# A change to a kernel

A Trainium2 kernel in raw Bass. Each change is traced through the code before it is run; then its result is given, and at the end why.

## The inputs

From the reference program:

~~~python
D_MODEL = 1024
BATCH = 1
SEQ = 2048
DEPTH = 2
MIX_WIDTH = D_MODEL
BRANCH = MIX_WIDTH // 2
GLA_HEADS = 4
GLA_DK = BRANCH // 2 // GLA_HEADS
GLA_DV = BRANCH // GLA_HEADS
GLA_RANK = 16
GLA_TAU = 16.0
GLA_CHUNK = 64
SGU_GROUPS = 4
SGU_CHUNK = 128
SGU_CH = BRANCH // SGU_GROUPS
RET_HEADS = 4
RET_DK = BRANCH // 2 // RET_HEADS
RET_DV = BRANCH // RET_HEADS
RET_CHUNK = 128
ROPE_BASE = 10000.0
POOL_WINDOWS = (2, 4, 8, 16)
POOL_CH = BRANCH // len(POOL_WINDOWS)
DN_ALPHA = (2 * DEPTH) ** 0.25
DN_BETA = (8 * DEPTH) ** -0.25
LN_EPS = 1e-5
EVEN_SIZES = (GLA_HEADS * GLA_DK, GLA_HEADS * GLA_DK, BRANCH, BRANCH, GLA_RANK,
              BRANCH, BRANCH, BRANCH)
ODD_SIZES = (RET_HEADS * RET_DK, RET_HEADS * RET_DK, BRANCH, BRANCH,
             BRANCH, BRANCH)
DEPTH_2 = 1
H_A = 4
DK_A = 128
DV_A = 128
W_A = H_A * DV_A
CONV_W = 4
CHUNK = 64
H_B = 4
R_KV = 128
DV_B = 128
W_B = H_B * DV_B
H_IDX = 8
D_IDX = 64
TOPK_MAX = 256
Q_BLOCK = 128
N_BUCKETS = 32
def setup_inputs(seed=0):
    out = dict(first_inputs(seed))
    for name, value in second_inputs(seed + 1).items():
        if name != "x":
            out[name + "_2"] = value
    return out
def setup_inputs(seed=0):
    import zlib
    import numpy as np
    out = dict(_drawn_inputs(seed))
    spreads = {}
    factors = {'l0_w_a2': 3.321,
     'l0_b_a': 7.945,
     'l0_gla_norm_g': 3.48,
     'l0_sgu_ln_g': 8.0,
     'l0_sgu_ln_b': 8.0,
     'l0_b_s': 5.332,
     'l1_ret_norm_g': 3.554,
     'l1_pool_scale': 7.653,
     'b_ada_2': 4.463,
     'g_gdn_2': 14.971,
     'g_kv_2': 8.0,
     'rel_bias_2': 5.045,
     'g_post_2': 3.889}
    for name, (base, spread) in spreads.items():
        noise = np.random.default_rng([zlib.crc32(name.encode()), seed]).standard_normal(out[name].shape)
        drawn = base * np.exp(spread * noise) if base else spread * noise
        out[name] = __import__('jax').numpy.asarray(drawn.astype(out[name].dtype))
    for name, factor in factors.items():
        out[name] = (out[name] * factor).astype(out[name].dtype)
    return out
~~~

## The kernel

This version passes the check below. Parts that the changes do not touch are left out, as marked.

~~~python
import math
from contextlib import ExitStack
import numpy as np
import concourse.bass as bass
from concourse import mybir
F32 = mybir.dt.float32
BF16 = mybir.dt.bfloat16
I32 = mybir.dt.int32
ALU = mybir.AluOpType
ACT = mybir.ActivationFunctionType
AX = mybir.AxisListType
P = 128
SEQ, D = 2048, 1024
# ... lines 14 to 28 left out
    def inc(self):
        return self.sem, 1
    def upto(self, i, k=None):
        return self.sem, i * self.per + (self.per if k is None else k) + self.first
# ... lines 33 to 49 left out
    def inc(self):
        self.count += 1
        return self.sem, 1
    def settle(self):
        self.eng.wait_ge(self.sem, self.count)
# ... lines 55 to 89 left out
class Turned:
    def __init__(self, sem, hT, stored):
        self.hT, self.stored, self.h_in = hT, stored, Signal(sem("s_h_in"))
    def load(self, eng, i):
        eng.dma_start(self.hT[:], self.stored[i]).then_inc(self.h_in.sem, 16)
# ... lines 95 to 119 left out
class Streamed:
# ... lines 121 to 206 left out
    def sum_rows(self, dve, r, k):
# ... lines 208 to 210 left out
        if k == 1:
            dve.wait_ge(*self.xsum.upto(r, 1))
            dve.tensor_tensor(self.s2, self.s1, self.a11, ALU.subtract).then_inc(*self.xsum.inc())
        if k == 2:
            dve.tensor_tensor(self.s3, self.a11, self.a21, ALU.subtract).then_inc(*self.xsum.inc())
        if k == 3:
            dve.wait_ge(*self.xsum.upto(r, 2))
            dve.tensor_tensor(self.s4, self.a12, self.s2, ALU.subtract).then_inc(*self.xsum.inc())
    def sum_weights(self, dve, r, q, g, k, start=False):
        n, t = 4 * r + g, g % 2
        if k == 0:
            dve.wait_ge(*self.weights(g, r, 0))
            dve.tensor_tensor(self.t1[t], self.w12[t], self.w11[t], ALU.subtract).then_inc(*self.wsum.inc())
        if k == 1:
# ... lines 225 to 228 left out
            dve.tensor_tensor(self.t2, self.w22[t], self.t1[t], ALU.subtract).then_inc(*self.wsum.inc())
        if k == 2:
# ... lines 231 to 233 left out
            dve.tensor_tensor(self.t3, self.t2, self.w11[t], ALU.subtract).then_inc(*self.wsum.inc())
        if k == 3:
            dve.wait_ge(*self.wsum.upto(n, 2))
            dve.wait_ge(*self.made.upto(n, 3))
            dve.tensor_tensor(self.t4[t], self.w21[t], self.t2, ALU.subtract).then_inc(*self.wsum.inc())
# ... lines 239 to 288 left out
EVEN_W = 3088
def even_layer(nc, x, ident_d, w_a2, b_a, gla_g, sgu_g, sgu_b, w_s, b_s, w_out, ln_g, ln_b, consts, x_next,
# ... lines 291 to 293 left out
    with ExitStack() as ctx:
        sem = ctx.enter_context(Semaphores(nc, "e_"))
        def sb(name, shape, dt=F32):
            return ctx.enter_context(nc.sbuf_tensor("e_" + name, shape, dt))
# ... lines 298 to 327 left out
        S = sb("S", [P, 2, P])
# ... lines 329 to 587 left out
        def _(dve):
# ... lines 589 to 611 left out
            def body(b):
# ... lines 613 to 618 left out
                dve.scalar_tensor_tensor(la[:], zk[:, 0:256], 0.0, lt[:], ALU.min, ALU.subtract).then_inc(*la_ready.inc())
# ... lines 620 to 661 left out
                for g in range(4):
                    dve.tensor_scalar(usv[u][:, 512 + g * P:512 + (g + 1) * P], usv[u][:, 512 + g * P:512 + (g + 1) * P], mv[:, g, 0:1],
                                      rs2[:, g:g + 1], ALU.subtract, ALU.mult)\
# ... lines 665 to 705 left out
                dve.tensor_scalar(cat[:], cat[:], lnmv[:, 0:1], lnrs[:, 0:1], ALU.subtract, ALU.mult)\
# ... lines 707 to 749 left out
ODD_W, ODD_TABLES, ADA_N = 2560, 21504, 3 * D // BLOCKS
# ... lines 751 to 753 left out
PI_B = float(np.float32(TWO_PI - PI_A) // np.float32(2 ** -20) * np.float32(2 ** -20))
PI_C = TWO_PI - PI_A - PI_B
ROUND = 1.5 * 2 ** 23
def odd_layer(nc, x, angles, c, w_ada, b_ada, ret_g, w_pool, pool_scale, w_out, ln_g, ln_b, consts, x_next, own, arena, xb,
# ... lines 758 to 760 left out
    with ExitStack() as ctx:
        sem = ctx.enter_context(Semaphores(nc, "o_"))
        def sb(name, shape, dt=F32):
            return ctx.enter_context(nc.sbuf_tensor("o_" + name, shape, dt))
# ... lines 765 to 803 left out
        S = sb("S", [P, 2, P])
# ... lines 805 to 825 left out
        gsig_ready, gate_ready, ones_ready = sig("gsig"), sig("gate"), sig("ones")
# ... lines 827 to 1071 left out
        def _(dve):
# ... lines 1073 to 1081 left out
            def reduce(dst, quarter, done, k):
                dve.tensor_scalar(rnd, ang[:], 1 / TWO_PI, quarter, ALU.mult, ALU.add).then_inc(*o.inc())
                o.settle()
                dve.tensor_scalar(rnd, rnd, ROUND, ROUND, ALU.add, ALU.subtract).then_inc(*o.inc())
# ... lines 1086 to 1110 left out
            def rotate(i, u, between):
# ... lines 1112 to 1120 left out
                dve.tensor_tensor(rot[:, :, 0:32], ra[:], rb[:], ALU.subtract).then_inc(*o.inc())
# ... lines 1122 to 1154 left out
            def gate_heads(i, u, to):
                dve.wait_ge(*rs_ready.upto(i))
                for h in range(4):
                    dve.tensor_scalar(to[:, h * P:(h + 1) * P], op[:, h * P:(h + 1) * P], mv[:, h, 0:1], rs[:, h:h + 1],
                                      ALU.subtract, ALU.mult).then_inc(*o.inc())
                o.settle()
                dve.tensor_tensor(to[:, 0:512], to[:, 0:512], gates[u][:, 0:512], ALU.mult).then_inc(*oc_ready.inc())
            def body(b):
# ... lines 1163 to 1242 left out
                dve.tensor_scalar(rows[:], rows[:], lnmv[:, 0:1], lnrs[:, 0:1], ALU.subtract, ALU.mult)\
# ... lines 1244 to 1255 left out
        def _(pool):
# ... lines 1257 to 1268 left out
            def gate(i, u, sigmoids):
                pool.wait_ge(*gsig_ready.upto(i))
                pool.tensor_tensor(gates[u], gates[u], sigmoids[:], ALU.mult).then_inc(*o.inc())
                o.settle()
                pool.tensor_tensor(gates[u][:, 0:512], gates[u][:, 0:512], ret_row[:], ALU.mult).then_inc(*o.inc())
                pool.tensor_tensor(gates[u][:, 512:1024], gates[u][:, 512:1024], scale_row[:], ALU.mult)\
                    .then_inc(*gate_ready.inc())
            def body(b):
                i, u = b.i, b.unit
                if not b.last:
# ... lines 1279 to 1283 left out
                    gate(i, u, gt)
                    if b.last_pair:
                        gate(i + 1, u + 1, gates_last)
# ... lines 1287 to 1301 left out
def delta_layer(nc, x, mod, conv_w, a_log, dt_bias, g_gdn, g_post, consts, gate_row,
                hT_out, oa_out, own, arena, xb, ident, hT, nxt):
    seg_d, big_d, lev_d = consts
    WA = DELTA_W
    with ExitStack() as ctx:
        sem = ctx.enter_context(Semaphores(nc, "d_"))
        def sb(name, shape, dt=F32):
            return ctx.enter_context(nc.sbuf_tensor("d_" + name, shape, dt))
# ... lines 1310 to 1366 left out
        S = sb("S", [P, 4, P])
# ... lines 1368 to 1418 left out
        def _(sp):
# ... lines 1420 to 1424 left out
            for i in range(3):
                sp.wait_ge(*hs_ready.upto(i))
                sp.dma_start(xb[:, i % 2, :], x[(i + 2) * P:(i + 3) * P, :]).then_inc(x_in[i % 2].sem, 16)
                if i < 2:
                    sp.wait_ge(*hT_ready.upto(i))
                    sp.dma_start(hT_out[i], hT[:]).then_inc(h_stored.sem, 16)
            def body(b):
# ... lines 1432 to 1446 left out
                if not b.last2:
                    sp.wait_ge(*hT_ready.upto(b.i + 2))
                    sp.dma_start(hT_out[b.i + 2], hT[:]).then_inc(h_stored.sem, 16)
# ... lines 1450 to 1458 left out
        def _(pe):
# ... lines 1460 to 1472 left out
            def project(i, n, halves=(0, 1)):
                c, t = (n // 4, n % 4) if n < 12 else (3 + (n - 12) // 2, n % 2)
                if t == 0 and 0 in halves:
# ... lines 1476 to 1479 left out
                if c < 3:
                    for k in range(4 * halves[0], 4 * halves[-1] + 4):
                        m = pe.matmul(bank[c % 2][:, t * P:(t + 1) * P], W_in[:, k, (4 * c + t) * P:(4 * c + t + 1) * P],
                                      hT[:, k * P:(k + 1) * P], start=(k == 0), stop=(k == KT - 1))
                else:
                    a = QKV + (c - 3) * ZH
                    for k in range(4 * t + 2 * halves[0], 4 * t + 2 * halves[-1] + 2):
                        m = pe.matmul(bank[c % 2][:, 0:ZH], hT[:, k * P:(k + 1) * P], W_in[:, k, a:a + ZH],
                                      start=(k == 0), stop=(k == KT - 1))
                if t == (3 if c < 3 else 1) and 1 in halves:
# ... lines 1490 to 1651 left out
        def _(act):
# ... lines 1653 to 1661 left out
            def norm_x(p):
                act.activation(hb[:], xb[:, p, :], ACT.Square, accum_out=xss[:]).then_inc(*o.inc())
# ... lines 1664 to 1667 left out
            def turn_h(i):
                act.wait_ge(h_stored.sem, 16 * i + 1)
                for half in range(2):
                    act.wait_ge(*hT_made.upto(i, half + 1))
                    act.activation(hT[:, half * 512:(half + 1) * 512], bank[half][:], ACT.Copy).then_inc(*hT_ready.inc())
# ... lines 1673 to 1829 left out
        def _(dve):
# ... lines 1831 to 1865 left out
            def decays(i):
                dve.wait_ge(*ge_ready.upto(i))
                dve.tensor_tensor(bg[:], bg[:], beta[:], ALU.mult).then_inc(*o.inc())
                dve.tensor_tensor(gcb[:], gc[:], nlb[:], ALU.subtract).then_inc(*o.inc())
# ... lines 1870 to 1873 left out
                for a in (0, DC):
                    dve.tensor_tensor(D2[a:a + DC], by_head[6][a:a + DC, :, a:a + DC], over_heads(big[a:a + DC, 1, :], 4), ALU.subtract)\
# ... lines 1876 to 1885 left out
            def normalise_qk(i):
                dve.wait_ge(*rs_ready.upto(i))
                dve.tensor_scalar_mul(rs[:, 0:4], rs[:, 0:4], float(P) ** -0.5).then_inc(*o.inc())
# ... lines 1889 to 1894 left out
            def mask_products(i):
# ... lines 1896 to 1901 left out
                dve.tensor_tensor(T[:], over_heads(eye, 4), T[:], ALU.subtract).then_inc(*T_ready.inc())
# ... lines 1903 to 1925 left out
            def body(b):
# ... lines 1927 to 1932 left out
                for s in range(5):
                    dve.wait_ge(*RX_made.upto(i, s + 1))
                    if s < 4:
                        dve.tensor_tensor(T[:], T[:], by_chunk[5], ALU.subtract).then_inc(*o.inc())
                    dve.tensor_tensor(R[:], R[:], by_chunk[3], ALU.subtract).then_inc(*join_ready.inc())
# ... lines 1938 to 1953 left out
                for n in range(2):
                    a = 64 * n
                    dve.wait_ge(*wS_made.upto(i, n + 1))
                    dve.tensor_tensor(vnew[a:a + 64], u[a:a + 64], by_head[2][a:a + 64], ALU.subtract).then_inc(*vnew_ready.inc())
# ... lines 1958 to 1965 left out
                if i == BLOCKS - 2:
                    dve.wait_ge(*nxt.tables())
                    dve.tensor_tensor(nxt.rb, nxt.rb, nxt.rb31, ALU.subtract).then_inc(*nxt.rb_ready.inc())
# ... lines 1969 to 2043 left out
TOPK = 256
N_BUCKETS = 32
WIDE = 512
ROUNDS = 14
EARLY_MIX = 6
HELD = BLOCKS - 3
FIRST_TOPK = TOPK // P
SHARES = ((1, 2), (2, 2), (2, 2), (3, 0))
FAR = 1e30
# ... lines 2053 to 2059 left out
    def upto(self, i, k=None):
        return self.sem, sum(self.counts[:i]) + (self.counts[i] if k is None else k)
class SparseIn:
    def __init__(self, sem, arena, ahead, h_first, rows, g_kv, rel_bias, consts, bias, late, bias_scratch):
        flip_d, late_d, onehot_d = consts
        self.ahead, self.W_in, self.h_first = ahead, ahead.W_in, h_first
        self.hT, self.second, self.bias, self.late, self.scratch = h_first.hT, rows[:, 0, :], bias, late, bias_scratch
# ... lines 2067 to 2101 left out
    def product(self, pe, banks, i, c, tiles):
        out_, source = banks[c % 2], self.second if i == 1 else self.hT
# ... lines 2104 to 2136 left out
    def keep(self, act, o, banks, i, c, eps, iqT=None):
# ... lines 2138 to 2141 left out
        elif c == 1:
# ... lines 2143 to 2147 left out
            act.activation(self.csq, self.ckv, ACT.Square, accum_out=self.css).then_inc(*self.proj_ready.inc())
# ... lines 2149 to 2166 left out
    def keep_rows(self, pool, i):
        pool.wait_ge(*self.cn_ready.upto(i))
        pool.tensor_copy(self.ckvr[:, i, :], self.cn).then_inc(*self.ckvr_ready.inc())
def key_chunks(i):
    return [(a, min(WIDE, (i + 1) * P - a)) for a in range(0, (i + 1) * P, WIDE)]
def score_order(i):
    pieces, order = key_chunks(i), []
    for first in range(0, len(pieces), 2):
        pair = pieces[first:first + 2]
        for turn in range(len(pair)):
            order += [(pair[(h + turn) % len(pair)], h) for h in range(IDX_HEADS)]
    return order
def sparse_layer(nc, x, w_uv, w_out, consts, gate_row, oa_in, out, own, rows, ident):
    iota_d, halves_d = consts
    with ExitStack() as ctx:
        sem = ctx.enter_context(Semaphores(nc, "s_"))
        def sb(name, shape, dt=F32):
            return ctx.enter_context(nc.sbuf_tensor("s_" + name, shape, dt))
        def sig(name, per=1):
            return Signal(sem(name), per)
        W_out = sb("w_out", [P, KT, D])
        ikT, ckvT, ckvr, qbT, z, catT, sgz, iw = own.ikT, own.ckvT, own.ckvr, own.qbT, own.z, own.catT, own.sgz, own.iw
        bias, late = own.bias, own.late
        pT = sb("pT", [P, 4, 4, P])
        Lg = sb("Lg", [P, 2, SEQ])
        acc = sb("acc", [P, SEQ])
        selb = sb("selb", [P, SEQ])
        passed = sb("passed", [P, SEQ], BF16)
        cat, xb = rows[:, 0, :], rows[:, 1, :]
        iqT = sb("iqT", [P, 4, P])
        iota = sb("iota", [P, 8])
        halves = sb("halves", [P, ROUNDS + 1])
        uv = sb("uv", [P, 4, P])
        ones = sb("ones", [P, 1])
        far = sb("far", [P, 1])
        eps = sb("eps", [P, 1])
        lo = sb("lo", [P, 1])
        hi = sb("hi", [P, 1])
        ahead = sb("ahead", [P, 1])
        mid = sb("mid", [P, 1])
        nmid = sb("nmid", [P, 1])
        excess = sb("excess", [P, 1])
        above = sb("above", [P, 1])
        few = sb("few", [P, 1])
        cnt = sb("cnt", [P, 1])
        equals = sb("equals", [P, 1])
        step = sb("step", [P, 1])
        steps = sb("steps", [P, ROUNDS + 1])
        nsteps = sb("nsteps", [P, ROUNDS + 1])
        best = sb("best", [P, 8])
        match = sb("match", [P, 8])
        thr = sb("thr", [P, 1])
        bad = sb("bad", [P, 2])
        nbad = sb("nbad", [1, 2], I32)
        mx = sb("mx", [P, 4])
        psum_ = sb("psums", [P, 4])
        prec = sb("prec", [P, 4])
        oT = sb("oT", [P, 4, P])
        mss = sb("mss", [P, 2])
        mrs = sb("mrs", [P, 1])
        squares = catT
        relu = Lg[:, 1, :].rearrange("p (n c) -> p n c", n=4)
        work, other = Lg[:, 0, :], pT[:].rearrange("p n b t -> p (n b t)")
        bank = [ctx.enter_context(nc.psum_tensor(f"s_ps{n}", [P, 512], F32)) for n in range(8)]
        by_head = [b[:].rearrange("p (h t) -> p h t", h=4) for b in bank]
        LG_BANKS, IDX_BANKS = (2, 3, 4), (2, 3, 5, 4)
        pieces = [len(key_chunks(i)) for i in range(BLOCKS)]
        scored = [8 * n if i >= FIRST_TOPK else 0 for i, n in enumerate(pieces)]
        loaded, wout_loaded = sig("loaded"), sig("w_out")
        x_in, oa_in_s, stored = sig("x_in"), sig("oa_in"), sig("stored")
        half_made, last_ready = sig("half_made"), sig("last_ready", 2)
        proj_ready, ckvr_ready, cT_ready = own.proj_ready, own.ckvr_ready, own.cT_ready
        idx_made, relu_ready, relu_used = (Varied(sem(n), scored) for n in ("idx_made", "relu", "relu_used"))
        found = [1 if i >= FIRST_TOPK else 0 for i in range(BLOCKS)]
        bad_ready, nbad_made, nbad_ready = (Varied(sem(n), found) for n in ("bad", "nbad_made", "nbad"))
        turn_act, turn_dve = (Varied(sem(n), [3 * f for f in found]) for n in ("turn_act", "turn_dve"))
        eps_ready, selb_ready = sig("eps"), sig("selb")
        chosen, selb_made = (Varied(sem(n), found) for n in ("chosen", "selb_made"))
        far_ready = sig("far")
        lg_made, lg_read, pt_made, pt_ready, pv_made = (
            Varied(sem(n), [4 * n for n in pieces]) for n in ("lg_made", "lg_read", "pt_made", "pt", "pv_made"))
        mx_ready, exp_ready = sig("mx", 4), sig("exp", 4)
        zsig_ready, gz_ready, oT_ready, uv_made, ob_ready = sig("zsig"), sig("gz"), sig("oT"), sig("uv_made"), sig("ob")
        catT_made, catT_ready, y_made, mss_ready, mrs_ready, mix_ready, out_ready = (
            sig("catT_made", 2), sig("catT", 2), sig("y_made"), sig("mss"), sig("mrs"), sig("mix"), sig("out_ready"))
        branch = sem("branch")
        orders = {n: sem("order_" + n) for n in ("act", "dve", "pool")}
        block = ctx.enter_context(nc.Block())
        small = [(iota[:], iota_d), (halves[:], halves_d), (uv[:], w_uv.rearrange("h r d -> r h d"))]
        NSMALL = 16 * len(small)
        @block.sync
        def _(sp):
            sp.dma_start(cat[:, 0:512], oa_in[0:P, :]).then_inc(oa_in_s.sem, 16)
            sp.dma_start(xb[:], x[0:P, :]).then_inc(x_in.sem, 16)
            with nc.allow_non_contiguous_dma(reason="small tables"):
                for dst, src in small:
                    sp.dma_start(dst, src).then_inc(loaded.sem, 16)
                sp.dma_start(W_out[:], w_out.rearrange("(k p) n -> p k n", p=P)).then_inc(wout_loaded.sem, 16)
            for i in range(BLOCKS):
                if i + 3 < BLOCKS:
                    sp.wait_ge(*proj_ready.upto(i + 2))
                    own.h_first.load(sp, i + 3)
                if i == HELD:
# ... lines 2270 to 2280 left out
                if i + 1 < BLOCKS and i != HELD:
# ... lines 2282 to 2286 left out
        def _(pe):
# ... lines 2288 to 2304 left out
            for i in range(BLOCKS):
# ... lines 2306 to 2340 left out
                for h in range(4):
                    if h == 0:
                        project(i + 2, 0, (0, 1, 2))
                        if i and i != HELD + 1:
                            pe.wait_ge(*mix_ready.upto(i - 1))
# ... lines 2346 to 2355 left out
                    if i == HELD + 1:
# ... lines 2357 to 2396 left out
                            o = 64 * (h % 2)
                            pe.matmul(bank[IDX_BANKS[m % 4]][:, 0:w], iqT[o:o + 64, h // 2, :], ikT[o:o + 64, a:a + w],
                                      start=True, stop=True).then_inc(*idx_made.inc())
                if i == HELD:
                    pe.wait_ge(*catT_ready.upto(i))
                else:
                    mix(i, 0, EARLY_MIX)
                if FIRST_TOPK <= i + 1 < BLOCKS:
                    pe.wait_ge(*cT_ready.upto(min(i + 2, BLOCKS - 1)))
                    pe.wait_ge(*bad_ready.upto(i + 1))
                    pe.matmul(bank[4][0:1, 0:2], ones[:], bad[:], start=True, stop=True).then_inc(*nbad_made.inc())
                scores = scored[i + 2] if i + 2 < BLOCKS else 0
                mixed = 2 * KT if i == HELD else EARLY_MIX
                if scores:
                    pe.wait_ge(*proj_ready.upto(i + 2, 2))
                    for n in range(0, scores, 4):
                        score(n, n + 4)
                        then = mix_goal(n + 4, scores)
                        mix(i, mixed, then)
                        mixed = max(mixed, then)
                mix(i, mixed, 2 * KT)
        @block.scalar
        def _(act):
            o = Order(act, orders["act"])
            act.preload_act_table_set(TABLES)
            def project(i, c):
                if i < BLOCKS:
                    own.keep(act, o, bank, i, c, eps, iqT)
            def copy_ckvT(i):
                if i < BLOCKS:
                    own.copy_latent(act, bank[4], i)
            def search(j, turn, k):
                n = sum(a + b for a, b in SHARES[:turn]) + SHARES[turn][0] + k
                if k == 0:
                    act.wait_ge(*turn_act.upto(j, turn + 1))
                o.settle()
                act.activation(passed[:, 0:(j + 1) * P], acc[:, 0:(j + 1) * P], ACT.Sign, bias=nmid[:, 0:1],
                               accum_out=excess[:]).then_inc(*o.inc())
                o.settle()
                act.activation(above[:], excess[:], ACT.Sign, bias=few[:, 0:1]).then_inc(*o.inc())
                o.settle()
                act.activation(nmid[:], above[:], ACT.Identity, scale=nsteps[:, n + 1:n + 2], bias=nmid[:, 0:1])\
                   .then_inc(*(turn_dve if k + 1 == SHARES[turn][1] else o).inc())
            def root_rows(i, at):
                if i < BLOCKS - 1:
                    act.wait_ge(*y_made.upto(i))
                for half in range(2):
                    if i == BLOCKS - 1:
                        act.wait_ge(*(y_made.upto(i) if half else half_made.upto(0)))
                    act.activation(Lg[:, 0, 0:512] if i == BLOCKS - 1 and not half else squares[:, half * 512:(half + 1) * 512], bank[at + half][:], ACT.Square,
                                   accum_out=mss[:, half:half + 1]).then_inc(*(mss_ready if half else o).inc())
                act.wait_ge(*mss_ready.upto(i))
                act.activation(mss[:, 0:1], mss[:, 0:1], ACT.Identity, bias=mss[:, 1:2]).then_inc(*o.inc())
                o.settle()
                act.activation(mrs[:], mss[:, 0:1], ACT.Ln, bias=eps[:, 0:1], scale=1.0 / D).then_inc(*o.inc())
                o.settle()
                act.activation(mrs[:], mrs[:], ACT.Exp, scale=-0.5).then_inc(*mrs_ready.inc())
            act.wait_ge(*eps_ready.upto(0))
            act.wait_ge(*far_ready.upto(0))
            for i in range(BLOCKS):
                n_pieces = pieces[i]
                act.wait_ge(*proj_ready.upto(i))
                if i:
                    act.wait_ge(*gz_ready.upto(i - 1))
                act.activation(sgz[:], z[:, i % 2, :], ACT.Exp, scale=-1.0).then_inc(*o.inc())
                o.settle()
                act.activation(sgz[:], sgz[:], ACT.Ln, bias=1.0).then_inc(*o.inc())
                o.settle()
                act.activation(sgz[:], sgz[:], ACT.Exp, scale=-1.0).then_inc(*zsig_ready.inc())
                for h in range(4):
                    act.wait_ge(*mx_ready.upto(i, h + 1))
                    act.activation(Lg[:, h % 2, 0:(i + 1) * P], Lg[:, h % 2, 0:(i + 1) * P], ACT.Exp, bias=mx[:, h:h + 1],
                                   accum_out=psum_[:, h:h + 1]).then_inc(*exp_ready.inc())
                    if h == 1:
                        project(i + 2, 0)
                        project(i + 2, 1)
                    if h == 3:
                        project(i + 2, 2)
                    for c, (a, w) in enumerate(key_chunks(i)):
                        n = h * n_pieces + c
                        act.wait_ge(*pt_made.upto(i, n + 1))
                        if n >= 4:
                            act.wait_ge(*pv_made.upto(i, n - 3))
                        act.activation(pT[:, n % 4, 0:w // P, :], by_head[6 + n % 2][:, 0:w // P, :], ACT.Copy)\
                           .then_inc(*pt_ready.inc())
                        if FIRST_TOPK <= i + 1 < BLOCKS and SHARES[h][1]:
                            if c == (n_pieces - 1 if h == 0 else (n_pieces - 1) // 2):
                                search(i + 1, h, 0)
                            if c == n_pieces - 1:
                                search(i + 1, h, 1)
                if i == HELD + 1:
                    root_rows(i - 1, 0)
                act.wait_ge(*catT_made.upto(i, 1))
                act.activation(catT[:, 0:512], bank[2][:], ACT.Copy).then_inc(*catT_ready.inc())
                act.wait_ge(*pv_made.upto(i))
                act.activation(oT[:], by_head[5], ACT.Copy).then_inc(*oT_ready.inc())
                copy_ckvT(i + 2)
                act.wait_ge(*catT_made.upto(i))
                act.activation(catT[:, 512:1024], bank[3][:], ACT.Copy).then_inc(*catT_ready.inc())
                if FIRST_TOPK <= i + 1 < BLOCKS:
                    act.wait_ge(*chosen.upto(i + 1))
                    act.activation(selb[:, 0:(i + 2) * P], passed[:, 0:(i + 2) * P], ACT.Identity, scale=FAR, bias=far[:, 0:1])\
                       .then_inc(*selb_made.inc())
                project(i + 2, 3)
                def rectify(numbers):
                    for n in numbers:
                        w = score_order(i + 2)[n][0][1]
                        act.wait_ge(*idx_made.upto(i + 2, n + 1))
                        if n >= 4:
                            act.wait_ge(*relu_used.upto(i + 2, n - 3))
                        act.activation(relu[:, n % 4, 0:w], bank[IDX_BANKS[n % 4]][:, 0:w], ACT.Relu).then_inc(*relu_ready.inc())
                scores = scored[i + 2] if i + 2 < BLOCKS else 0
                rectify(range(scores))
                if i != HELD:
                    root_rows(i, 6)
                o.end_block()
        @block.vector
        def _(dve):
            o = Order(dve, orders["dve"])
            dve.memset(eps[:], RMS_EPS).then_inc(*eps_ready.inc())
            dve.memset(ones[:], 1.0).then_inc(*o.inc())
            dve.memset(far[:], -FAR).then_inc(*far_ready.inc())
            def normalise_ckv(i):
                if i < BLOCKS:
                    own.normalise(dve, i)
            dve.wait_ge(loaded.sem, NSMALL)
            def do(instruction):
                instruction.then_inc(*o.inc())
                o.settle()
            do(dve.tensor_copy(selb[:, 0:P], late[:]))
            dve.tensor_copy(lo[:], ones[:]).then_inc(*selb_ready.inc())
            o.end_block()
            def equal_scores(W):
# ... lines 2530 to 2541 stand in the diff
                dve.wait_ge(branch, 1)
                dve.sem_clear(branch)
                with dve.Fori(0, TOPK // 8):
                    dve.max(best[:], work[:, 0:W]).then_inc(branch, 1)
                    dve.wait_ge(branch, 1)
                    dve.match_replace(work[:, 0:W], best[:], work[:, 0:W], -3e38).then_inc(branch, 1)
                    dve.wait_ge(branch, 2)
                    dve.sem_clear(branch)
                dve.tensor_tensor(other[:, 0:W], work[:, 0:W], acc[:, 0:W], ALU.is_equal).then_inc(branch, 1)
                dve.wait_ge(branch, 1)
                dve.tensor_scalar_mul(selb[:, 0:W], other[:, 0:W], -FAR).then_inc(branch, 1)
                dve.wait_ge(branch, 2)
                dve.sem_clear(branch)
            def start_search(j):
                W = (j + 1) * P
                bounded = W - TOPK + 1
                if W <= 2 * WIDE:
                    dve.tensor_reduce(lo[:], acc[:, 0:TOPK], AX.X, ALU.min).then_inc(*o.inc())
                    do(dve.tensor_reduce(hi[:], acc[:, 0:bounded], AX.X, ALU.max))
                    do(dve.tensor_scalar(hi[:], hi[:], lo[:, 0:1], None, ALU.subtract))
                elif bounded <= 2 * WIDE:
                    do(dve.tensor_scalar(hi[:], ahead[:], lo[:, 0:1], None, ALU.subtract))
                else:
# ... lines 2565 to 2573 stand in the diff
                    dve.wait_ge(*turn_dve.upto(j, turn))
# ... lines 2575 to 2581 stand in the diff
                    else:
                        do(dve.tensor_tensor(hi[:], mid[:], step[:], ALU.add))
                if SHARES[turn][1]:
                    dve.tensor_scalar_mul(nmid[:], mid[:], -1.0).then_inc(*turn_act.inc())
            def set_aside(j):
                W = (j + 1) * P
                do(dve.tensor_scalar(passed[:, 0:W], acc[:, 0:W], hi[:, 0:1], 0.0, ALU.is_ge, ALU.add, accum_out=cnt[:]))
                do(dve.scalar_tensor_tensor(work[:, 0:W], passed[:, 0:W], -FAR, acc[:, 0:W], ALU.mult, ALU.add))
            def choose(j):
                W = (j + 1) * P
                do(dve.tensor_scalar(cnt[:], cnt[:], -1.0, float(TOPK), ALU.mult, ALU.add))
# ... lines 2593 to 2605 stand in the diff
                dve.wait_ge(*nbad_made.upto(j))
                dve.tensor_copy(nbad[:], bank[4][0:1, 0:2]).then_inc(*nbad_ready.inc())
                dve.wait_ge(*nbad_ready.upto(j))
                o.settle()
                equal = dve.value_load(nbad[0:1, 0:1], min_val=0, max_val=P)
                unfound = dve.value_load(nbad[0:1, 1:2], min_val=0, max_val=P)
                with dve.If(equal > 0):
                    equal_scores(W)
                with dve.If(unfound > 0):
                    general(W)
            def mix_rows(i, to=cat, at=6):
                dve.wait_ge(*mrs_ready.upto(i))
                for half in range(2):
                    sl = slice(half * 512, (half + 1) * 512)
                    dve.scalar_tensor_tensor(to[:, sl], bank[at + half][:], mrs[:, 0:1], gate_row[:, sl], ALU.mult, ALU.mult)\
                       .then_inc(*(mix_ready if half else o).inc())
            for i in range(BLOCKS):
                W, n_pieces, j = (i + 1) * P, pieces[i], i + 1
                searched = FIRST_TOPK <= j < BLOCKS
                for h in range(4):
                    lg = Lg[:, h % 2, 0:W]
                    if h >= 2:
                        dve.wait_ge(*pt_made.upto(i, (h - 1) * n_pieces))
                    for c, (a, w) in enumerate(key_chunks(i)):
                        n = h * n_pieces + c
                        dve.wait_ge(*lg_made.upto(i, n + 1))
                        dve.scalar_tensor_tensor(lg[:, a:a + w], bank[LG_BANKS[n % 3]][:, 0:w], float(P) ** -0.5,
                                                 selb[:, a:a + w], ALU.mult, ALU.add).then_inc(*lg_read.inc())
                    dve.wait_ge(*lg_read.upto(i, (h + 1) * n_pieces))
                    near = max(0, (i - 1) * P)
                    do(dve.tensor_tensor(lg[:, near:W], lg[:, near:W], bias[:, h, 2 * P - (W - near):], ALU.add))
                    dve.tensor_reduce(mx[:, h:h + 1], lg, AX.X, ALU.max, negate=True).then_inc(*mx_ready.inc())
                    if searched and h == 0:
                        dve.tensor_tensor(acc[:, j * P:(j + 1) * P], acc[:, j * P:(j + 1) * P], late[:], ALU.add).then_inc(*o.inc())
                    if i and i != HELD + 1 and h == 0:
                        mix_rows(i - 1)
                    if searched:
                        if h == 0:
                            start_search(j)
                        search(j, h)
                    if h == 2:
                        normalise_ckv(i + 2)
# ... lines 2648 to 2655 stand in the diff
                dve.wait_ge(*gz_ready.upto(i))
                for h in range(4):
                    dve.scalar_tensor_tensor(cat[:, 512 + h * P:512 + (h + 1) * P], by_head[5][:, h, :], prec[:, h:h + 1],
                                             z[:, i % 2, h * P:(h + 1) * P], ALU.mult, ALU.mult)\
# ... lines 2660 to 2665 stand in the diff
                    dve.memset(selb[:, 0:j * P], 0.0).then_inc(*o.inc())
                    do(dve.tensor_copy(selb[:, j * P:(j + 1) * P], late[:]))
                if j < BLOCKS:
                    dve.tensor_copy(lo[:], ones[:]).then_inc(*selb_ready.inc())
                def weigh(numbers):
                    order = score_order(i + 2)
                    for n in numbers:
                        (a, w), h = order[n]
                        if n == 18:
                            dve.wait_ge(*relu_used.upto(i + 2, 16))
                            dve.tensor_reduce(lo[:], acc[:, 0:TOPK], AX.X, ALU.min).then_inc(*o.inc())
                        if n == 20:
                            bounded = min(2 * WIDE, (i + 3) * P - TOPK + 1)
                            dve.tensor_reduce(ahead[:], acc[:, 0:bounded], AX.X, ALU.max).then_inc(*o.inc())
                        dve.wait_ge(*relu_ready.upto(i + 2, n + 1))
                        dst, weight = acc[:, a:a + w], iw[:, h:h + 1]
                        earlier = [m for m in range(n) if order[m][0] == (a, w)]
                        if not earlier:
                            dve.tensor_scalar(dst, relu[:, n % 4, 0:w], weight, None, ALU.mult).then_inc(*relu_used.inc())
                        else:
                            dve.wait_ge(*relu_used.upto(i + 2, earlier[-1] + 1))
                            dve.scalar_tensor_tensor(dst, relu[:, n % 4, 0:w], weight, dst, ALU.mult, ALU.add)\
                               .then_inc(*relu_used.inc())
                scores = scored[i + 2] if i + 2 < BLOCKS else 0
                weigh(range(scores))
                if scores:
                    dve.wait_ge(*relu_used.upto(i + 2))
                if j == BLOCKS:
                    dve.wait_ge(x_in.sem, 16 * i + 16)
                    mix_rows(i)
                    for half in range(2):
                        sl = slice(half * 512, (half + 1) * 512)
                        if half:
                            dve.wait_ge(*mix_ready.upto(i))
                        else:
                            o.settle()
                        dve.tensor_tensor(xb[:, sl], xb[:, sl], cat[:, sl], ALU.add).then_inc(*last_ready.inc())
                o.end_block()
        @block.gpsimd
        def _(pool):
            def ckv_rows(i):
                if i < BLOCKS:
                    own.keep_rows(pool, i)
# ... lines 2709 to 2722 stand in the diff
def shape_constants():
    f = lambda m: np.ascontiguousarray(np.asarray(m).astype(np.float32))
    j = np.arange(P)
    up = j[:, None] <= j[None, :]
    same = (j[:, None] // GLA_CHUNK) == (j[None, :] // GLA_CHUNK)
    c = dict(c_ident=f(np.eye(P)), c_chunk=f(np.stack([(same & up) / 16, (same & ~up) / 16], 1)),
             c_causal=f(same & up), c_tril=f(up))
    half = 32
    inv = (np.float32(10000.0) ** (-np.arange(half, dtype=np.float32) / np.float32(half))).astype(np.float32)
    c["c_inv"] = f(np.tile(inv, (P, 1)))
    lg = np.log(1.0 - 2.0 ** (-5.0 - np.arange(HEADS, dtype=np.float64)))
    rel = j[None, :] - j[:, None]
    c["c_dmat"] = f(np.stack([np.where(rel >= 0, np.exp(np.maximum(rel, 0) * g), 0) / 8 for g in lg], 1))
    w = np.zeros((P, HEADS, P))
    for h in range(HEADS):
        w[64 * (h % 2):64 * (h % 2) + 64, h, :] = np.exp((j + 1.0) * lg[h]) / 8
    c["c_winter"] = f(w)
    c["c_wstate"] = f(np.exp((P - 1.0 - j)[:, None] * lg[None, :]))
    c["c_gammac"] = f(np.exp(P * lg)[2 * np.arange(2)[None, :] + (j // 64)[:, None]])
    band = np.zeros((P, 12, P))
    for w_, win in enumerate(POOL_WINDOWS):
        d = j[None, :] - j[:, None]
        band[:, w_] = ((d >= 0) & (d < win)) / win - np.eye(P)
        band[:, 4 + w_] = ((d + P >= 0) & (d + P < win)) / win
        band[:, 8 + w_] = ((d >= 0) & (d < win)) / np.minimum(j + 1, win)[None, :] - np.eye(P)
    c["c_band"] = f(band)
    late = same & ~up
    first = np.broadcast_to((j < GLA_CHUNK)[:, None], (P, P))
    c["c_seg"] = f(np.stack([same & up, late, first, ~first], 1))
    row_, col = (j % DC)[:, None], np.arange(DC)[None, :]
    c["c_big"] = f(np.stack([~(row_ > col), ~(row_ <= col)], 1) * 1e30)
    c["c_lev"] = f(np.stack([(row_ // (2 * n) == col // (2 * n)) & (row_ // n % 2 == 1) & (col // n % 2 == 0) for n in LEVELS]
                            + [row_ == col], 1))
    c["c_flip"] = f(np.eye(P)[::-1])
    c["c_late"] = f((j[None, :] > j[:, None]) * -FAR)
    dist = 255 - np.arange(384)
    n = np.maximum(dist, 1).astype(np.float32)
    big = 16 + (np.log(n / np.float32(16)) / np.float32(math.log(8)) * np.float32(16)).astype(np.int32)
    bucket = np.where(dist < 16, dist, np.minimum(big, N_BUCKETS - 1))
    c["c_onehot"] = f((np.arange(N_BUCKETS)[:, None] == bucket[None, :]) & (dist >= 0)[None, :])
    c["c_iota"] = f(np.tile(np.arange(1, 9), (P, 1)))
    c["c_halves"] = f(np.tile(0.5 ** np.arange(1, ROUNDS + 2), (P, 1)))
    return c
def build(nc, t, out, x1, x2, hT, oa, bias_scratch, mod_parts):
    def layer(prefix, names):
        return [t[prefix + n] for n in names.split()]
    def last(names):
        return [t[n + "_2"][0] for n in names.split()]
    def const(names):
        return tuple(t["c_" + n] for n in names.split())
    def odd_part(g):
        lo, hi = ODD_W // 4 * g, ODD_W // 4 * (g + 1)
        places = ((0, 512, 0), (512, 1024, 1024), (1024, 2048, -512), (2048, ODD_W, 0))
        return [(max(lo, a) - lo, max(lo, a) + off, min(hi, b) - max(lo, a)) for a, b, off in places if max(lo, a) < min(hi, b)]
    def even_part(g):
        lo, hi = EVEN_W // 4 * g, EVEN_W // 4 * (g + 1)
        places = ((0, 1024, 0), (1024, 2064, 512), (2064, 2576, -1040), (2576, EVEN_W, 0))
        return [(max(lo, a) - lo, max(lo, a) + off, min(hi, b) - max(lo, a)) for a, b, off in places if max(lo, a) < min(hi, b)]
    with ExitStack() as ctx:
        sem = ctx.enter_context(Semaphores(nc, "g_"))
        def sb(name, shape, dt=F32):
            return ctx.enter_context(nc.sbuf_tensor(name, shape, dt))
# ... lines 2785 to 2811 left out
        nxt = SparseIn(sem, arena, sparse, Turned(sem, turned, hT), xb, t["g_kv_2"][0], t["rel_bias_2"],
                       const("flip late onehot"), bias, late, bias_scratch)
        delta_layer(nc, x2, mod, *last("conv_w a_log dt_bias g_gdn g_post"),
                    const("seg big lev"), gate_row, hT, oa, delta, arena, xb, ident, turned, nxt)
        both.close()
        sparse_layer(nc, x2, *last("w_uv w_out"), const("iota halves"), gate_row, oa,
                     out.rearrange("a s d -> (a s) d"), nxt, xb, ident)
def kernel(**inputs):
# ... lines 2820 to 2832 left out
    hT = nc.dram_tensor("hT", [BLOCKS, P, D], F32).ap()
# ... lines 2834 to 2836 left out
    build(nc, t, out, x1, x2, hT, oa, bias_scratch, mod_parts)
    r = _run(nc, [arrays], core_ids=[0])
    return r.results[0]["out"]
~~~

## The check

Each version is built for the chip and then run in the instruction-level simulator with its race detector on. The run must end, and the outputs must be finite and agree with the reference within bounds. A version can fail by a data race, a semaphore race, a deadlock, NaN or inf, wrong values, a read of memory that it has not written, or a refusal by the build. The simulator fills memory that was never written with NaN and refuses most reads of bytes that still belong to an earlier tile.

## Change 1, to the kernel above

~~~diff
--- before.py
+++ after.py
@@ -2530,12 +2530,11 @@
                 def step_(instruction, n):
                     instruction.then_inc(branch, 1)
                     dve.wait_ge(branch, n)
-                step_(dve.tensor_scalar(work[:, 0:W], acc[:, 0:W], thr[:, 0:1], 0.0, ALU.is_equal, ALU.add, accum_out=equals[:]), 1)
-                step_(dve.tensor_tensor(cnt[:], equals[:], cnt[:], ALU.subtract), 2)
-                step_(dve.tensor_scalar(cnt[:], cnt[:], 1.0, float(TOPK), ALU.mult, ALU.add), 3)
-                step_(dve.tensor_tensor_scan(other[:, 0:W], work[:, 0:W], work[:, 0:W], 0.0, ALU.add, ALU.max), 4)
-                step_(dve.scalar_tensor_tensor(work[:, 0:W], other[:, 0:W], cnt[:, 0:1], work[:, 0:W], ALU.is_gt, ALU.mult), 5)
-                step_(dve.scalar_tensor_tensor(selb[:, 0:W], work[:, 0:W], -FAR, selb[:, 0:W], ALU.mult, ALU.add), 6)
+                step_(dve.tensor_scalar(match[:], iota[:], cnt[:, 0:1], 3e38, ALU.is_gt, ALU.mult), 1)
+                step_(dve.tensor_tensor(best[:], best[:], match[:], ALU.add), 2)
+                step_(dve.match_replace(other[:, 0:W], best[:], work[:, 0:W], -3e38), 3)
+                step_(dve.tensor_scalar(other[:, 0:W], other[:, 0:W], thr[:, 0:1], -FAR, ALU.is_equal, ALU.mult), 4)
+                step_(dve.tensor_tensor(selb[:, 0:W], other[:, 0:W], selb[:, 0:W], ALU.add), 5)
                 dve.sem_clear(branch)
             def general(W):
                 dve.tensor_copy(work[:, 0:W], acc[:, 0:W]).then_inc(branch, 1)
@@ -2565,9 +2564,7 @@
                     do(dve.tensor_reduce(hi[:], acc[:, 2 * WIDE:bounded], AX.X, ALU.max))
                     do(dve.tensor_scalar(hi[:], hi[:], ahead[:, 0:1], lo[:, 0:1], ALU.max, ALU.subtract))
                 dve.memset(few[:], W - 2 * TOPK + 1.5).then_inc(*o.inc())
-                dve.tensor_scalar(nsteps[:], halves[:], hi[:, 0:1], -1.0, ALU.mult, ALU.mult).then_inc(*o.inc())
-                do(dve.tensor_scalar(steps[:], halves[:], hi[:, 0:1], None, ALU.mult))
-                do(dve.tensor_scalar(mid[:], steps[:, 0:1], lo[:, 0:1], None, ALU.add))
+                do(dve.tensor_scalar(mid[:], hi[:], 0.5, lo[:, 0:1], ALU.mult, ALU.add))
             def search(j, turn):
                 W = (j + 1) * P
                 if turn:
@@ -2575,7 +2572,11 @@
                     do(dve.tensor_scalar_mul(mid[:], nmid[:], -1.0))
                 first = sum(a + b for a, b in SHARES[:turn])
                 for n in range(first, first + SHARES[turn][0]):
-                    do(dve.tensor_scalar(passed[:, 0:W], acc[:, 0:W], mid[:, 0:1], 0.0, ALU.is_ge, ALU.add, accum_out=cnt[:]))
+                    dve.tensor_scalar(passed[:, 0:W], acc[:, 0:W], mid[:, 0:1], 0.0, ALU.is_ge, ALU.add, accum_out=cnt[:]).then_inc(*o.inc())
+                    if n == 0:
+                        dve.tensor_scalar(nsteps[:], halves[:], hi[:, 0:1], -1.0, ALU.mult, ALU.mult).then_inc(*o.inc())
+                        dve.tensor_scalar(steps[:], halves[:], hi[:, 0:1], None, ALU.mult).then_inc(*o.inc())
+                    o.settle()
                     do(dve.tensor_scalar(step[:], cnt[:], TOPK - 0.5, steps[:, n:n + 1], ALU.is_ge, ALU.mult))
                     if n < ROUNDS - 1:
                         do(dve.scalar_tensor_tensor(mid[:], mid[:], step[:, 0:1], steps[:, n + 1:n + 2], ALU.add, ALU.subtract))
@@ -2593,13 +2594,13 @@
                 do(dve.tensor_scalar(cnt[:], cnt[:], 8.0, None, ALU.min))
                 do(dve.max(best[:], work[:, 0:W]))
                 dve.tensor_scalar(match[:], iota[:], cnt[:, 0:1], 0.0, ALU.is_equal, ALU.add, accum_out=step[:]).then_inc(*o.inc())
-                do(dve.scalar_tensor_tensor(best[:], iota[:], cnt[:, 0:1], best[:], ALU.is_equal, ALU.mult, accum_out=thr[:]))
-                dve.tensor_scalar(passed[:, 0:W], acc[:, 0:W], thr[:, 0:1], 0.0, ALU.is_ge, ALU.add, accum_out=cnt[:])\
+                do(dve.scalar_tensor_tensor(match[:], iota[:], cnt[:, 0:1], best[:], ALU.is_equal, ALU.mult, accum_out=thr[:]))
+                dve.tensor_scalar(passed[:, 0:W], acc[:, 0:W], thr[:, 0:1], 0.0, ALU.is_ge, ALU.add, accum_out=equals[:])\
                    .then_inc(*chosen.inc())
                 dve.wait_ge(*chosen.upto(j))
                 o.settle()
-                dve.tensor_scalar(bad[:, 1:2], cnt[:], step[:, 0:1], TOPK - 0.5, ALU.mult, ALU.is_lt).then_inc(*o.inc())
-                dve.tensor_scalar(bad[:, 0:1], cnt[:], float(TOPK), None, ALU.not_equal).then_inc(*bad_ready.inc())
+                dve.tensor_scalar(bad[:, 1:2], equals[:], step[:, 0:1], TOPK - 0.5, ALU.mult, ALU.is_lt).then_inc(*o.inc())
+                dve.tensor_scalar(bad[:, 0:1], equals[:], float(TOPK), None, ALU.not_equal).then_inc(*bad_ready.inc())
             def check_chosen(j):
                 W = (j + 1) * P
                 dve.wait_ge(*selb_made.upto(j))
@@ -2648,8 +2649,6 @@
                 if searched:
                     dve.wait_ge(*pt_made.upto(i, 3 * n_pieces))
                     set_aside(j)
-                if i == HELD + 1:
-                    mix_rows(i - 1, own.hT, 0)
                 dve.wait_ge(*exp_ready.upto(i))
                 do(dve.reciprocal(prec[:], psum_[:]))
                 dve.wait_ge(*uv_made.upto(i))
@@ -2660,6 +2659,8 @@
                        .then_inc(*(ob_ready if h == 3 else o).inc())
                 if searched:
                     choose(j)
+                    if i == HELD + 1:
+                        mix_rows(i - 1, own.hT, 0)
                     dve.wait_ge(*pv_made.upto(i))
                     check_chosen(j)
                 elif j < BLOCKS:
@@ -2709,14 +2710,12 @@
             def gate(i):
                 pool.wait_ge(*zsig_ready.upto(i))
                 pool.tensor_tensor(z[:, i % 2, :], z[:, i % 2, :], sgz[:], ALU.mult).then_inc(*gz_ready.inc())
+            gate(0)
             for i in range(BLOCKS):
-                if i != HELD + 1:
-                    gate(i)
                 ckv_rows(i + 2)
-                if i == HELD:
-                    gate(i + 1)
                 if i == BLOCKS - 1:
                     break
+                gate(i + 1)
                 pool.wait_ge(*mix_ready.upto(i))
                 pool.wait_ge(x_in.sem, 16 * i + 16)
                 pool.tensor_tensor(xb[:], xb[:], (own.hT if i == HELD else cat)[:], ALU.add).then_inc(*out_ready.inc())
~~~

### Trace

1. Diff inventory.
- `equal_scores`: six `branch` steps become five. They read `iota`, `cnt`, `match`, `best`, `work`, `other`, `thr`, `selb` and write `match`, `best`, `other`, `selb`.
- `start_search`: the writes of `nsteps` and `steps` go, and `mid` comes from `hi` and `lo`.
- `search`: `nsteps` and `steps` are written at n == 0, behind the first count.
- `choose`: the product goes to `match` instead of `best`, and the count to `equals` instead of `cnt`.
- DVE body: `mix_rows(i - 1, own.hT, 0)` for i == HELD + 1 moves from before `exp_ready` to after `choose(j)`. It touches banks 0 and 1, `mrs`, `own.hT`, `mix_ready`.
- Pool: `gate(0)` is hoisted and `gate(i + 1)` runs in every block before `mix_ready`.

2. `equal_scores`, numbers. Suppose hi passes 250 scores. Then `cnt` = 6, `best` holds the eight largest of the rest and `thr` = best[6]. `(iota > 6) * 3e38` puts 3e38 in places 7 and 8, and the sum stays finite. `match_replace` takes out the first six occurrences. What still equals `thr` is a surplus tie and receives -FAR. Ties fall from the end, as the old scan did. A row with exactly 256 loses nothing. A row with raw `cnt` above 8 has fewer than 256 passed, or ties at `thr`. If fewer, `bad[:, 1:2]` sends it to `general`, which rewrites `selb`. If the eighth value is tied up to 256 or more, is the clamp harmful? The old code computed the need from equals and count, while the new one removes only eight. With raw `cnt` 10 and ties reaching 256, two too few would be kept. That needs more than eight scores inside one final interval together with a tie at `thr`, so it depends on data; it stays a small value risk.

3. Lifetime of `work`. `work` is `Lg[:, 0, :]`, written by `set_aside` after `pt_made.upto(i, 3 * n_pieces)`. Printed writers of that half afterwards are the next block's DVE and `root_rows` of the last block, where nothing is searched. `other` is `pT`, and `dve.wait_ge(*pv_made.upto(i))` still precedes `check_chosen`. The new read finds its data.

4. `start_search` and `search`. `halves[0]` is 0.5, so `mid` is unchanged. `steps` is first read after the added `o.settle()`. ACT reads `nsteps` behind `turn_act`, which DVE raises after that settle; the previous block's ACT reads ended before `turn_dve`. `hi` was settled by `do`. This hunk is ordered.

5. `choose`. The first instruction writes `match` and increments `o`; the next also writes `match`, with no settle between. Formerly it wrote `best`. Is a write after write on one engine ordered? The Trainium skill calls the Vector queue strict FIFO and says that an op is followed by a pipeline drain, yet warns that this drain does not make a same-engine read-after-write safe; it does not say how a write after write fares. Nobody uses the first value of `match`, so the value is harmless. Whether it is reported is open. `equals` is read after `chosen` and `o.settle()`, which is enough.

6. Pool gates. Calls run 0, then 1 to 15 in blocks 0 to 14: sixteen, one per block. Can `gate(i + 1)` starve `mix_ready(i)`? It needs `zsig_ready(i + 1)`, raised at the head of ACT block i+1 after `proj_ready(i + 1)` and `gz_ready(i)`. Pool supplied `gz_ready(i)` one iteration before, and `ckv_rows(i + 2)` precedes the gate. ACT's end of block i needs `y_made(i)`, not the pool's addition. Slots of `z` alternate, so `gate(15)` touches slot 1. No cycle shows in printed lines.

7. The moved `mix_rows`. HELD = 13, so it runs at i = 14, j = 15, which is searched. It waits for `mrs_ready.upto(13)`; ACT raises that in `root_rows(13, 0)` before `catT_made(14, 1)`. Could SP hold `oa_in` of block 14 until `out_ready(13)`, making a cycle through `uv_made(14)`? The SP lines for HELD are left out, so no verdict rests there.

8. Readers moved with it: `mrs[:, 0:1]` is read twice by DVE, once per half. The next writer of `mrs` is ACT in `root_rows(14, 6)`: `act.activation(mrs[:], mss[:, 0:1], ACT.Ln, ...)`, then the Exp. What orders that write after the DVE read? `root_rows` waits for `y_made(14)`, `mss_ready(14)` and its own `o`; no wait names `mix_ready`.

9. Before the change the chain was: DVE reads `mrs` in `mix_rows(13)`, later raises `ob_ready(14)`, PE transposes cat, ACT raises `catT_ready(14)`, PE finishes mix 14 and raises `y_made(14)`, ACT writes `mrs`. The read stood before `ob_ready`, so it was covered. Now DVE order is `ob_ready(14)`, `choose(15)` with `chosen` and `bad_ready`, and only then the two reads.

10. Do other signals cover it? ACT waits for `chosen.upto(15)`, raised inside `choose`, too early. PE waits for `bad_ready.upto(15)`, raised by the last instruction of `choose`, again before `mix_rows`. `scored[16]` does not exist, so `scores` is 0 and no `relu_used` wait intervenes. `project(16, ...)` is empty. PE's `mix_ready` wait at h == 0 excludes i = 14, and the next one is in block 15. Pool's `mix_ready(13)` leads to `out_ready(13)`, which `y_made(14)` does not need on printed lines. Inside `mix` the PE lines are left out, but it fills banks 6 and 7, whereas `mix_rows(13)` frees banks 0 and 1.

11. Timing: after `bad_ready` PE issues the count matmul and the rest of mix 14, then ACT runs squares, sum and Ln, while DVE runs two ops of 512 columns. The read probably comes first by the clock, but no semaphore makes it so. A late DVE would scale row block 13 with block 14's factor or with a bare logarithm.

12. Weighing. The replacement of the tie path and the gates hold, apart from the data-dependent clamp. The fault met first is the `mrs` pair in block 14: DVE reads for block 13 against ACT's write for block 14, unordered on printed lines. The adjacent double write of `match` is a second candidate of the same kind, met earlier in the run if it counts. The forecast is a data race report, with some doubt left by the omitted PE lines.

Verdict before the run: it fails with a data race (chance of passing: 27 in 100).

### Result

The version failed with a data race.

~~~text
RaceCondition: Single-core race (core 0)
WRITE(s_match) without proper synchronization with prior op WRITE(s_match) which is DVE instruction #3407, but this WRITE is only synchronized with DVE instructions through #3406.
Prior Instruction I-27129 : DVE TensorScalarPtr wait:S[s_order_dve]>=49 out=[dt.float32@s_match_set:[[8, 128], [1, 8]], dt.float32@s_step_set:[[1, 128], [1, 1]]] in=[dt.float32@s_iota_set:[[8, 128], [1, 8]], dt.float32@s_cnt_set:[[1, 128], [1, 1]], 0] op0=AluOpType.is_equal reverse0=False op1=AluOpType.add reverse1=False apply_transpose=False is_tensor_scalar_addr=False is_scalar_tensor_tensor=False is_tensor_tensor_scan=False negate_second_output=False  update:S[s_order_dve]++1
Current Instruction I-27130 : DVE TensorScalarPtr out=[dt.float32@s_match_set:[[8, 128], [1, 8]], dt.float32@s_thr_set:[[1, 128], [1, 1]]] in=[dt.float32@s_iota_set:[[8, 128], [1, 8]], dt.float32@s_cnt_set:[[1, 128], [1, 1]], dt.float32@s_best_set:[[8, 128], [1, 8]]] op0=AluOpType.is_equal reverse0=False op1=AluOpType.mult reverse1=False apply_transpose=False is_tensor_scalar_addr=False is_scalar_tensor_tensor=True is_tensor_tensor_scan=False negate_second_output=False  update:S[s_order_dve]++1
~~~

## Trying a fix

Step 5 holds: DVE #3407, I-27129, and I-27130 both write `s_match`, while the latter is synchronized only through #3406. The first needs `do`. Steps 8 to 10 find the separate `mrs` hazard; ACT needs `mix_ready(13)` before `root_rows(14)`, which keeps the moved mix.

~~~diff
--- before.py
+++ after.py
@@ -2439,4 +2439,6 @@
                    .then_inc(*(turn_dve if k + 1 == SHARES[turn][1] else o).inc())
             def root_rows(i, at):
+                if i == HELD + 1:
+                    act.wait_ge(*mix_ready.upto(i - 1))
                 if i < BLOCKS - 1:
                     act.wait_ge(*y_made.upto(i))
@@ -2594,5 +2596,5 @@
                 do(dve.tensor_scalar(cnt[:], cnt[:], 8.0, None, ALU.min))
                 do(dve.max(best[:], work[:, 0:W]))
-                dve.tensor_scalar(match[:], iota[:], cnt[:, 0:1], 0.0, ALU.is_equal, ALU.add, accum_out=step[:]).then_inc(*o.inc())
+                do(dve.tensor_scalar(match[:], iota[:], cnt[:, 0:1], 0.0, ALU.is_equal, ALU.add, accum_out=step[:]))
                 do(dve.scalar_tensor_tensor(match[:], iota[:], cnt[:, 0:1], best[:], ALU.is_equal, ALU.mult, accum_out=thr[:]))
                 dve.tensor_scalar(passed[:, 0:W], acc[:, 0:W], thr[:, 0:1], 0.0, ALU.is_ge, ALU.add, accum_out=equals[:])\
~~~

`do` completes the first `match` write before the second. The ACT wait puts both `mrs` reads before block 14's write; DVE has by then received `chosen`'s ACT inputs, and `mix_ready(14)` itself needs the later `mrs_ready(14)`, so no printed cycle appears. The left-out SP lines at HELD could still tie block 14's load to the delayed mix, and the tie clamp could alter values. A pass is more likely than either. Chance of passing: 77 in 100.

The patched version passed the check.

The run shows that both edits together pass and that nothing deadlocks; neither was run alone, and nothing ran on a chip. The patch cures the write pair and keeps every line of the change's intent. For that pair the added wait changes no value that is read. The wait in `root_rows` also holds back block 14's squares, which do not touch `mrs`; it could stand just before the `ACT.Ln` line. The forecast's SP doubt was a guess at left-out lines.

## Why change 1 failed

The check's rule comes from the message: a second DVE write to the same bytes, even though one engine makes both, must come after a wait or an explicit drain that covers the first. Before the change, the product went to `best[:]`, which a settled `dve.max` had written, so the neighbouring instructions shared no output. The new `equal_scores` needs `best` intact, and that is why the destination moved.

For this pair only the checker objects, as the code shows. Neither value of `match` from `choose` is read: `equal_scores` rewrites `match` and waits on `branch` before it reads it.

The trace in hindsight. The race outcome was right, but the deciding steps 8 to 11 chose another pair. Step 5 printed the reported pair and left it open; the message settles it.

Step 12 is false in "The fault met first is the `mrs` pair in block 14": `choose` first runs at i = 1, j = 2.

Step 6, "ACT's end of block i needs `y_made(i)`", fails for block 13, where `if i != HELD` skips `root_rows`.

Step 3's list of printed later writers omits `general` and the next block's ACT Exp on `Lg[:, h % 2, ...]` at h = 0 and 2. `general` runs after the read, and that Exp waits on `mx_ready`, which DVE raises after it, so neither does harm.

The `mrs` fault is likely, but no run reported it. The patched version closes it with `act.wait_ge(*mix_ready.upto(i - 1))` at i = HELD + 1. Steps 7 and 10 partly rest on left-out SP and PE lines. Step 2's clamp doubt remains in the patched version; no run shows it.

To carry over. When a DVE instruction's output is redirected to another scratch tile, check every earlier instruction that no wait or explicit drain yet covers for a read or a write of the same bytes; the check reports two such writes even if neither value is read. When reads move behind the signals that used to cover them, check the next writer on the other engine.
